# A change to a kernel

A Trainium2 kernel in raw Bass. Each change is traced through the code before it is run; then its result is given, and at the end why.

## The inputs

From the reference program:

~~~python
D_MODEL = 2048
BATCH = 1
SEQ = 512
DEPTH = 1
DEC_BATCH = 1
DEC_SEQ = 64
PAST_LEN = 256
CHUNK = 64
RMS_EPS = 1e-6
ROPE_BASE = 10000.0
MIX_WIDTH = D_MODEL
RET_WIDTH = MIX_WIDTH // 2
RET_HEADS = 8
RET_DV = RET_WIDTH // RET_HEADS
RET_DK = RET_DV
MLSTM_WIDTH = MIX_WIDTH - RET_WIDTH
MLSTM_HEADS = 4
MLSTM_DV = MLSTM_WIDTH // MLSTM_HEADS
MLSTM_DK = MLSTM_DV // 2
IN_SIZES = (RET_HEADS * RET_DK, RET_HEADS * RET_DK, RET_WIDTH, RET_WIDTH,
            MLSTM_HEADS * MLSTM_DK, MLSTM_HEADS * MLSTM_DK, MLSTM_WIDTH, MLSTM_WIDTH,
            MLSTM_HEADS, MLSTM_HEADS)
IN_COLS = sum(IN_SIZES)
PEER_HEADS = 8
PEER_QDIM = 256
N_KEYS = 128
N_EXPERTS = N_KEYS * N_KEYS
PEER_TOPK = 16
EXPERT_BLOCK = 128
PLE_DIM = 256
kernel_name = 'hymba_retention_mlstm_peer_stream_step'
_drawn_inputs = setup_inputs
def setup_inputs(seed: int = 0) -> dict:
    key = jax.random.key(seed)
    ks = jax.random.split(key, 32)
    def nrm(k, shape, scale):
        return scale * jax.random.normal(k, shape, jnp.float32)
    b_gates = jnp.concatenate([
        nrm(ks[10], (DEPTH, MLSTM_HEADS), 0.1),
        jnp.linspace(3.0, 6.0, MLSTM_HEADS, dtype=jnp.float32)[None, :] + nrm(ks[11], (DEPTH, MLSTM_HEADS), 0.1)],
        axis=-1)
    return {
        'x_prompt': nrm(ks[0], (BATCH, SEQ, D_MODEL), 1.0),
        'x_sample': nrm(ks[1], (DEC_BATCH, DEC_SEQ, D_MODEL), 1.0),
        'p_prompt': nrm(ks[2], (DEPTH, BATCH, SEQ, PLE_DIM), 1.0),
        'p_sample': nrm(ks[3], (DEPTH, DEC_BATCH, DEC_SEQ, PLE_DIM), 1.0),
        'state_ret': nrm(ks[4], (DEPTH, DEC_BATCH, RET_HEADS, RET_DK, RET_DV), 1.0),
        'state_mlstm_C': nrm(ks[5], (DEPTH, DEC_BATCH, MLSTM_HEADS, MLSTM_DK, MLSTM_DV), 0.5),
        'state_mlstm_n': nrm(ks[6], (DEPTH, DEC_BATCH, MLSTM_HEADS, MLSTM_DK), 0.5),
        'state_mlstm_m': nrm(ks[7], (DEPTH, DEC_BATCH, MLSTM_HEADS), 1.0),
        'g_mix': 1.0 + nrm(ks[8], (DEPTH, D_MODEL), 0.05),
        'w_in': nrm(ks[9], (DEPTH, D_MODEL, IN_COLS), D_MODEL ** -0.5),
        'b_gates': b_gates,
        'g_ret': 1.0 + nrm(ks[12], (DEPTH, RET_WIDTH), 0.05),
        'g_mlstm': 1.0 + nrm(ks[13], (DEPTH, MLSTM_WIDTH), 0.05),
        'w_out': nrm(ks[14], (DEPTH, MIX_WIDTH, D_MODEL), MIX_WIDTH ** -0.5),
        'g_ffn': 1.0 + nrm(ks[15], (DEPTH, D_MODEL), 0.05),
        'w_peer_q': nrm(ks[16], (DEPTH, D_MODEL, PEER_HEADS * PEER_QDIM), D_MODEL ** -0.5),
        'peer_keys1': nrm(ks[17], (DEPTH, N_KEYS, PEER_QDIM // 2), (PEER_QDIM // 2) ** -0.5),
        'peer_keys2': nrm(ks[18], (DEPTH, N_KEYS, PEER_QDIM // 2), (PEER_QDIM // 2) ** -0.5),
        'peer_u': nrm(ks[19], (DEPTH, N_EXPERTS, D_MODEL), D_MODEL ** -0.5),
        'peer_v': nrm(ks[20], (DEPTH, N_EXPERTS, D_MODEL), 0.5),
        'g_ple': 1.0 + nrm(ks[21], (DEPTH, D_MODEL), 0.05),
        'w_ple_gate': nrm(ks[22], (DEPTH, D_MODEL, D_MODEL), D_MODEL ** -0.5),
        'w_ple_proj': nrm(ks[23], (DEPTH, PLE_DIM, D_MODEL), PLE_DIM ** -0.5),
        'g_final': 1.0 + nrm(ks[24], (D_MODEL,), 0.05),
    }
def setup_inputs(seed=0):
    import zlib
    import numpy as np
    out = dict(_drawn_inputs(seed))
    spreads = {}
    factors = {'g_ple': 6.676}
    for name, (base, spread) in spreads.items():
        noise = np.random.default_rng([zlib.crc32(name.encode()), seed]).standard_normal(out[name].shape)
        drawn = base * np.exp(spread * noise) if base else spread * noise
        out[name] = __import__('jax').numpy.asarray(drawn.astype(out[name].dtype))
    for name, factor in factors.items():
        out[name] = (out[name] * factor).astype(out[name].dtype)
    return out
~~~

## The kernel

This version passes the check below. Parts that the changes do not touch are left out, as marked.

~~~python
from collections import Counter, deque
from contextlib import ExitStack
import numpy as np
import concourse.bass as bass
from concourse import mybir
F32 = mybir.dt.float32
U32 = mybir.dt.uint32
ALU = mybir.AluOpType
ACT = mybir.ActivationFunctionType
AX_X = mybir.AxisListType.X
P = 128
D = 2048
KT = D // P
PROMPT, SAMPLE = 512, 64
NB = PROMPT // P + 1
SB = NB - 1
# ... lines 17 to 28 left out
GROUPS = [[0], [1, 2], [3, SB]]
# ... lines 30 to 34 left out
DG = D // CG
G_RV, G_MK, G_MV, G_RG, G_MO = 6, 8, 10, 10, 12
IN_COL = [CG * i for i in range(6)] + [4 * RW + CG * i for i in range(4)] + [3 * RW, 3 * RW + CG] + [6 * RW, 6 * RW + CG]
EH, NKEY, TOPK = 8, 128, 16
HH = 2 * EH
NPICK = EH * TOPK
PAIRS = 4
PP = NPICK // PAIRS
PLE = 256
PK = PLE // P
GRP = 8
DEEP = 4
LAG = 12
ROWS = [NPICK // 2 if t == SB else NPICK for t in range(NB)]
ROW0 = [sum(ROWS[:t]) for t in range(NB)]
NROWS = sum(ROWS)
EMBEDS = [[0], [1, 2, 3], [SB]]
HALF = RD // 2
DENSE = [1, 2]
TOKENS = len(DENSE) * P
BATCH = 4
NBATCH = TOKENS // BATCH
# ... lines 57 to 68 stand in the diff
    return in_at(g, ZG) + 1 + CHAIN_AT[g][1] * x
def q_at(g, x):
    return out_at(g, DG) + CHAIN_AT[g][1] * x
# ... lines 72 to 83 stand in the diff
    return DENSE_AT[0] + DENSE_AT[1] * x
def embed_at(e, x):
    return EMBED_AT[e][0] + EMBED_AT[e][1] * x
PAIR_ROWS = [(0, 1, 16), (1, 1, 8), (2, 1, 5), (3, 1, 4), (4, 1, 3), (5, 3, 2), (8, 8, 1)]
NC = sum(n * w for _, n, w in PAIR_ROWS)
LOWEST = -3.0e38
FAR = 1.0e30
LOG_GAMMA = np.log(1.0 - 2.0 ** (-5.0 - np.arange(RH)))
M_FAR, M_ID, M_KEEP, M_FOLD = 0, P, 2 * P, 3 * P
M_IOTA = 4 * P
M_GAM = M_IOTA + P
M_ONE = M_GAM + 2 * 2 * RH
M_ROPE = M_ONE + 1
NMISC = M_ROPE + NB * RD
def constants():
    inv = np.float32(10000.0) ** (-np.arange(HALF, dtype=np.float32) / np.float32(HALF))
    pos = np.concatenate([np.arange(PROMPT), PAST + np.arange(SAMPLE), PAST + np.arange(SAMPLE)]).astype(np.float32)
    ang = (pos[:, None] * inv[None, :]).astype(np.float32)
# ... lines 102 to 115 left out
class Order:
    def __init__(self, nc, eng, name):
        self.eng, self.sem, self.n = eng, nc.alloc_semaphore(name), 0
    def did(self, ins):
        self.n += 1
        ins.then_inc(self.sem, 1)
    def wait(self):
        self.eng.wait_ge(self.sem, self.n)
class Beside:
    def __init__(self, program):
        self.program, self.at = program, -1e9
# ... lines 127 to 134 left out
def braid(*programs):
    live = [[-1e9, i, p] for i, p in enumerate(programs)]
    while live:
        first = min(live, key=lambda x: (x[0], x[1]))
        yield first[0]
        try:
            first[0] = max(first[0], next(first[2]))
        except StopIteration:
            live = [x for x in live if x is not first]
def gather_order():
    later = deque()
    for t in range(NB):
        for _ in range(3):
            if later and later[0][0] == "v":
                yield later.popleft()
        yield "c", t
        for u in range(ROW0[t], ROW0[t] + ROWS[t]):
            yield "u", u
            if t not in DENSE:
                later.append(("v", u))
            elif u % GRP == GRP - 1:
                later.append(("w", u // GRP))
            if later:
                what, x = later[0]
                if u >= (x if what == "v" else x * GRP) + LAG:
                    yield later.popleft()
    yield from later
def ring_plan():
# ... lines 163 to 170 stand in the diff
    return plan
def v_rows(x):
    return sum(max(0, min(x, ROW0[t] + ROWS[t]) - ROW0[t]) for t in range(NB) if t not in DENSE)
def block_of(row):
    return max(t for t in range(NB) if ROW0[t] <= row)
class Products:
    def __init__(self):
        self.use0, self.mm0, self.mm_after = {}, {}, []
        mm = 0
        order = []
        for g, grp in enumerate(GROUPS):
            order += [("in", g, ZG, len(grp)), ("out", g, DG, len(grp)), ("q", g, DG, 4)]
            if g == 1:
                order.append(("ple", 0, DG, len(EMBEDS[0])))
        order += [("ple", e, DG, len(EMBEDS[e])) for e in range(1, len(EMBEDS))]
        for what, g, groups, per in order:
            self.use0[what, g], self.mm0[what, g] = len(self.mm_after), mm
            for _ in range(groups):
# ... lines 189 to 197 left out
        for what, g in [("mix", 0), ("ffn", 0), ("mix", 1), ("ffn", 1), ("ple", 0), ("mix", 2), ("ffn", 2),
                        ("ple", 1), ("ple", 2)]:
# ... lines 200 to 216 left out
def build(nc, a, out):
    with ExitStack() as ctx:
        def sb(name, shape, dt=F32):
            return ctx.enter_context(nc.sbuf_tensor(name, shape, dt))
        def sem(name):
            return nc.alloc_semaphore(name)
        ring = sb("ring", [P, 8, D])
        arena = sb("arena", [P, 2 * D + 10240 + 2 * D])
# ... lines 225 to 229 left out
        eidx = sb("eidx", [P, 4, NPICK], U32)
# ... lines 231 to 256 left out
        iota, iota_p, one = misc[:, M_IOTA:M_IOTA + NC], misc[:, M_IOTA:M_IOTA + P], misc[:, M_ONE:M_ONE + 1]
        X0 = 2 * D
        X = arena[:, X0:X0 + 10240]
        B0 = X0 + 10240
        def hslot(t):
            at = (0, B0, B0 + D, 0, D)[t]
            return arena[:, at:at + D]
        def z(g, j, c0, c1):
# ... lines 265 to 268 left out
            return arena[:, at + c0:at + c1]
# ... lines 270 to 290 left out
            return z(g, 0, at, at + (blocks or n) * P)[0:MH, :]
        def v_mT(g):
            return heads(z(g, 0, Z_RK, Z_RV), 2 * MH)
        def v_C(g):
            return heads(z(g, 0, Z_RV, Z_MQ), MH)
        def v_qhT(g):
            return heads(z(g, 1, Z_RK, Z_RK + 512), MH)
        def v_smT(g):
            return heads(z(g, 1, Z_RK + 512, Z_RK + 1024), MH)
        def v_dw(g):
            return z(g, 1, Z_RV, Z_RV + 512)
        def v_mixT(g, j):
            return heads(z(g, j, Z_RK, Z_MQ), KT)
        def q_parts(g):
            n = len(GROUPS[g])
            big, small = (B0, D) if g == 0 else (X0, X0 + 5632)
            qT = arena[:, big:big + 4 * n * P].rearrange("p (c t) -> p c t", c=4)
            big += 4 * n * P
# ... lines 309 to 322 stand in the diff
        pin = ybuf[:, 0:3 * PLE].rearrange("p (b c) -> p b c", b=3)
        pT = X[:, 8192:8192 + 3 * PLE].rearrange("p (k t) -> p k t", k=PK)
        def gfin(e):
            return X[:, 0:D] if len(EMBEDS[e]) == 3 else X[:, 2 * D:3 * D]
        Wf = W[:, :, :].rearrange("p k c -> p (k c)")
        first_u, second_u = (Wf[:, x:x + TOKENS].bitcast(U32) for x in (0, TOKENS))
        first_f, second_f = Wf[:, 2 * TOKENS:3 * TOKENS], Wf[:, 3 * TOKENS:4 * TOKENS]
        indexT, weightT = Wf[:, 4 * TOKENS:6 * TOKENS], Wf[:, 6 * TOKENS:7 * TOKENS]
        def hot1(b):
            return Wf[:, 2048 + b % 2 * 512:2560 + b % 2 * 512].rearrange("p (t i) -> p t i", t=BATCH)
        def hot2(b):
            return Wf[:, 3072 + b % 2 * 512:3584 + b % 2 * 512].rearrange("p (t i) -> p t i", t=BATCH)
        def a_stage(b):
            return Wf[:, 4096 + b % 4 * 512:4608 + b % 4 * 512]
        def v_tiles(m):
            return (X[:, 0:VT * D] if m % 2 == 0 else Wf).rearrange("p (x d) -> p x d", x=VT)
        def a_chunk(c):
            at = actT[:, :, :].rearrange("p k t -> p (k t)")
# ... lines 341 to 345 left out
        grows, krows = ring[0:KT, 0, 0:4 * P], ring[:, 1, 0:2 * P]
# ... lines 347 to 359 left out
        misc_in, keys_in, gr_in, wg_in, m_in, nvs_in, sS_in, sC_in, s_out, c_out, n_out, m_out = (
            sem(x) for x in ("misc_in", "keys_in", "gains_in", "gate_w_in", "m_in", "nvs_in", "S_in", "C_in",
                             "S_out", "C_out", "n_out", "m_out"))
        x_in, hx_in = [sem("x_in0"), sem("x_in1")], [sem("hx_in0"), sem("hx_in1")]
        landed = [sem(f"w_landed{q}") for q in range(WQ)]
        used = [sem(f"w_used{q}") for q in range(WQ - 1)]
        mm = sem("products")
        z_taken, rg_taken, added, q_taken, scored, s_taken, sc_free = (
            sem(x) for x in ("z_taken", "rg_taken", "h_added", "q_taken", "scored", "s_taken", "sc_free"))
        g_t, g_c, k_t, k_c = sem("gains_turned"), sem("gains_copied"), sem("keys_turned"), sem("keys_copied")
        n_sq, n_ms, n_rt, n_rs, n_tr, n_cp, rsg_r = (
            sem("n_" + x) for x in ("squared", "mean", "rooted", "inverted", "turned", "copied", "decays"))
        g_mm, g_b, g_tr, g_row, r_dve, r_act, r_mm, r_cols = (
            sem("g_" + x) for x in ("mm", "biased", "turned", "rows", "rdve", "ract", "rmm", "cols"))
        roped, tq, te, ps_r, s_r, po_r, pu_r, su, o_c, sq_r, ms_r, rt_r, rd_r, or_n = (
            sem("r_" + x) for x in ("roped", "turned", "te", "scores", "masked", "out", "upd", "s_new", "out_c", "sq",
                                    "mean", "root", "inv", "normed"))
        tm, te_m, mxb, qh, th, te_h, wk, dwx, dwe, ps_m, s_m, po_m, pu_a, pu_b, cu_a, cu, sq_m, ms_m, rt_m, rd_m, om_c = (
            sem("l_" + x) for x in ("turned", "te", "max_bcast", "qhat", "turned_h", "te_h", "wkey", "dw_x", "dw", "scores",
# ... lines 379 to 385 stand in the diff
            sem("d_" + x) for x in ("split", "index_turned", "index_copied", "away", "hots1", "hots2", "a_mm", "a_copied", "a_turned",
                                    "a_turned_copied", "product", "added"))
        a_out = [sem(f"d_a_out{i}") for i in range(4)]
        chunk_in, tiles_in = [sem("d_chunk0"), sem("d_chunk1")], [sem("d_tiles0"), sem("d_tiles1")]
        u_used, v_used, gelud, weighted, g_in, c_ready, zeroed, folded, f_mm = (
            sem("x_" + x) for x in ("u_used", "v_used", "gelu", "weighted", "gain_in", "c_ready", "zeroed", "folded", "fold_mm"))
        p_in, wp_in, p_t, p_c, e_sig, e_proj, e_mul, e_add = (
            sem("e_" + x) for x in ("p_in", "wp_in", "p_turned", "p_copied", "sigmoid", "proj", "scaled", "added"))
        gf_in, f_sq, f_ms, f_rt, f_rs, y_ready, y_out = (
            sem("y_" + x) for x in ("gain_in", "squared", "mean", "rooted", "inverted", "ready", "out"))
        dve_o, act_o = Order(nc, nc.vector, "dve_order"), Order(nc, nc.scalar, "act_order")
        def load_w(sp, w, what, g, after_first=None):
            wv = w.rearrange("(k p) c -> p k c", p=P)
            for i in range(ZG if what == "in" else DG):
                U = prod.use0[what, g] + i
                c0 = IN_COL[i] if what == "in" else i * CG
                for q in range(WQ):
                    if U and q < WQ - 1:
                        sp.wait_ge(used[q], U)
                    elif U:
                        sp.wait_ge(mm, prod.mm_after[U - 1])
                    ks = slice(q * KQ, (q + 1) * KQ)
                    sp.dma_start(W[:, ks, :], wv[:, ks, c0:c0 + CG]).then_inc(landed[q], 16)
                if i == 0 and after_first:
                    after_first()
        def load_x(sp, t, dst, done):
            if t < SB:
                sp.dma_start(dst, a["x_prompt"][0, t * P:(t + 1) * P, :]).then_inc(done, 16)
            else:
                for c in range(2):
                    sp.dma_start(dst[c * SAMPLE:(c + 1) * SAMPLE, :], a["x_sample"][0]).then_inc(done, 16)
        def loads_of(j, g, first=0):
            return 16 * sum((2 if GROUPS[x][j] == SB else 1) for x in range(first, g + 1) if j < len(GROUPS[x]))
        def sp_chain(sp, g):
            grp, n, b0 = GROUPS[g], len(GROUPS[g]), blocks_before(g)
            if g == 1:
                sp.wait_ge(mm, prod.end("out", 0))
# ... lines 423 to 429 stand in the diff
            if g:
                sp.wait_ge(s_out, 16 * g)
                sp.dma_start(v_S(g).rearrange("p h v -> p (h v)"), s_keep).then_inc(sS_in, 16)
            def residual():
                if g:
                    sp.wait_ge(pt_r, 2 * (b0 + n))
                    sp.wait_ge(pt_m, 2 * (b0 + n))
                    for j, t in enumerate(grp):
                        load_x(sp, t, hslot(t), hx_in[j])
            load_w(sp, a["w_in"][0], "in", g)
            load_w(sp, a["w_out"][0], "out", g, residual)
            load_w(sp, a["w_peer_q"][0], "q", g)
        def sp_embed(sp, e):
# ... lines 443 to 449 stand in the diff
                sp.wait_ge(y_out, 16 * base)
            for j, t in enumerate(ts):
                if t < SB:
                    sp.dma_start(pin[:, j, :], a["p_prompt"][0, 0, t * P:(t + 1) * P, :]).then_inc(p_in, 16)
                else:
                    for c in range(2):
                        sp.dma_start(pin[c * SAMPLE:(c + 1) * SAMPLE, j, :], a["p_sample"][0, 0]).then_inc(p_in, 16)
            for k in range(PK):
                sp.dma_start(wp[:, k, :], a["w_ple_proj"][0, k * P:(k + 1) * P, :]).then_inc(wp_in, 16)
            if n < 3:
                load_final(sp, e)
            load_w(sp, a["w_ple_gate"][0], "ple", e)
            if n == 3:
                sp.wait_ge(e_proj, DG * (base + n))
                load_final(sp, e)
        def sp_dense(sp):
            for b in range(NBATCH):
                sp.wait_ge(a_c, b + 1)
# ... lines 468 to 474 stand in the diff
                if m * VT % CHUNK == 0:
                    c = m * VT // CHUNK
                    if c >= 2:
                        sp.wait_ge(at_tr, (c - 1) * CHUNK // VT)
                    for b in range(len(DENSE)):
                        sp.dma_start(a_chunk(c)[:, b, :], a_keep[b * P:(b + 1) * P, c * CHUNK * NKEY:(c + 1) * CHUNK * NKEY]
                                     ).then_inc(chunk_in[c % 2], 16)
                if m >= 2:
                    sp.wait_ge(d_done, 4 * (m - 1))
                for x in range(VT):
                    e0 = (m * VT + x) * NKEY
                    sp.dma_start(v_tiles(m)[:, x, :], a["peer_v"][0, e0:e0 + NKEY, :]).then_inc(tiles_in[m % 2], 16)
        def load_final(sp, e):
            sp.dma_start(gfin(e), a["g_final"].rearrange("(o d) -> o d", o=1).to_broadcast([P, D])).then_inc(gf_in, 16)
        def sync(sp):
            sp_chain(sp, 0)
            sp_chain(sp, 1)
# ... lines 492 to 502 left out
        def gpsimd(pool):
            for what, x in gather_order():
# ... lines 505 to 507 left out
                r = x - ROW0[t]
                ix = eidx[:, eslot(t), r:r + 1]
                slot, _, last = plan[what, x]
                if what == "u":
                    if t < SB and r % PP == 0:
                        pool.wait_ge(picked[t], r // PP + 1)
                    elif r == 0:
                        pool.wait_ge(picked[t], PAIRS)
# ... lines 516 to 520 left out
                elif last:
                    pool.wait_ge(v_used, v_rows(last[1]) + 1)
                pool.indirect_dma_start(ring[:, slot, :], None, a["peer_u" if what == "u" else "peer_v"][0], off(ix, 0)).then_inc(ring_in[slot], 16)
# ... lines 524 to 541 left out
        def pe_product(pe, what, g, n, lhs, room, at, side=None, after=None):
# ... lines 543 to 561 left out
        def pe_in(pe, g):
# ... lines 563 to 576 left out
            def room(i, j):
                if i >= 2 and G_RG <= i - 2 < G_MO:
                    pe.wait_ge(rg_taken, rg_count(g, i - 2, j))
                elif i >= 2:
# ... lines 581 to 583 left out
            side = pe_product(pe, "in", g, n, aT, room, at, braid(pe_rows(pe, g), pe_ret(pe, g), pe_mlstm(pe, g)))
# ... lines 585 to 601 left out
        def pe_ret(pe, g):
            grp, n, b0 = GROUPS[g], len(GROUPS[g]), blocks_before(g)
            for j, t in enumerate(grp):
                for f in range(2):
# ... lines 606 to 629 left out
                    elif g:
# ... lines 631 to 644 left out
        def pe_mlstm(pe, g):
            grp, n, b0 = GROUPS[g], len(GROUPS[g]), blocks_before(g)
            mT, qhT, smT, C = v_mT(g), v_qhT(g), v_smT(g), v_C(g)
            for j, t in enumerate(grp):
# ... lines 649 to 683 left out
                elif g:
# ... lines 685 to 756 left out
        def pe_scores(pe, g):
            n, b0 = len(GROUPS[g]), blocks_before(g)
            fresh = n * P - (SAMPLE if SB in GROUPS[g] else 0)
            qT = q_parts(g)[0]
            def score(i):
                for c in range(4):
                    x = HH * g + 4 * i + c
                    pe.wait_ge(q_taken, x + 1)
                    if i >= 2 and c % 2 == 0:
                        pe.wait_ge(s_taken, x - 8 + 2)
# ... lines 767 to 771 left out
            for i in range(DG):
                U = prod.use0["q", g] + i
                for q in range(WQ):
# ... lines 775 to 779 left out
                    for c in range(4):
                        if q == 0 and i >= 2 and c % 2 == 0:
                            pe.wait_ge(q_taken, HH * g + 4 * (i - 2) + c + 2)
# ... lines 783 to 795 left out
        def pe_build(pe):
            pe.wait_ge(q_taken, 3 * HH)
            pe.wait_ge(s_taken, 3 * HH)
            pe.wait_ge(split, 1)
# ... lines 800 to 844 left out
        def pe_embed(pe, e):
            ts, n, base = EMBEDS[e], len(EMBEDS[e]), embed_base(e)
            if e < 2:
                pe.wait_ge(q_taken, (2 + e) * HH)
                pe.wait_ge(s_taken, (2 + e) * HH)
# ... lines 850 to 860 left out
            pe.wait_ge(v_used, v_rows(ROW0[ts[-1]] + ROWS[ts[-1]]))
# ... lines 862 to 879 left out
            def room(i, j):
                if i >= 2:
                    pe.wait_ge(e_sig, DG * base + (i - 2) * n + j + 1)
                elif i and ts[-1] == SB:
                    pe.wait_ge(folded, 1)
            def after(i):
                for j in range(n):
                    if j:
                        pe.wait_ge(e_mul, DG * base + i * n + j)
                    elif i >= 2:
# ... lines 890 to 895 left out
        def tensor(pe):
# ... lines 897 to 905 left out
            for g in range(len(GROUPS)):
                if g == 1:
                    pe.wait_ge(q_taken, HH)
                    pe.wait_ge(s_taken, HH)
# ... lines 910 to 926 left out
        def act_in(act, g):
# ... lines 928 to 937 left out
            for j in range(n):
                junk = z(g, 0, 0, D) if g == 0 else xa(g, j)
                yield from act_rs(act, counts.stat["mix", g, j], xa(g, j), junk, at, 0.05)
            for i in range(ZG):
                for j in range(n):
# ... lines 943 to 952 left out
                    elif i < G_RG:
                        act.activation(dst, src, ACT.Identity, scale=rs).then_inc(z_taken, 1)
                    elif i < G_MO:
# ... lines 956 to 963 left out
        def act_rows(act, g):
# ... lines 965 to 967 left out
            act.copy(v_rowA(g), bank(6)[0:MH, 0:n * P]).then_inc(g_row, 1)
            act.copy(v_rowE(g, 1), bank(6)[0:MH, MAXB * P:MAXB * P + n * P]).then_inc(g_row, 1)
# ... lines 970 to 978 left out
        def act_ret(act, g):
            grp, n, b0 = GROUPS[g], len(GROUPS[g]), blocks_before(g)
            qkT, S = v_qkT(g), v_S(g)
            for j, t in enumerate(grp):
                for f in range(2):
# ... lines 984 to 987 left out
                    for s in range(2):
                        act.wait_ge(tq, 2 * r + s + 1)
                        act.copy(qkT[:, 4 * s:4 * s + 4, :], heads(bank(2 + s), 4)).then_inc(te, 1)
# ... lines 991 to 1001 left out
                    elif r == 2 * (b0 + n) - 1:
# ... lines 1003 to 1014 left out
                    act.copy(z(g, j, 4 * f * RD, 4 * (f + 1) * RD), bank(7)).then_inc(o_c, 1)
# ... lines 1016 to 1028 left out
        def act_mlstm(act, g):
# ... lines 1030 to 1037 left out
            for j, t in enumerate(grp):
# ... lines 1039 to 1043 left out
                for s in range(2):
                    act.wait_ge(tm, 2 * t + s + 1)
                    act.copy(mT[:, MH * s:MH * (s + 1), :], heads(bank(2 + s), MH)).then_inc(te_m, 1)
# ... lines 1047 to 1058 left out
                act.copy(v_qhT(g), heads(bank(2), MH)).then_inc(te_h, 1)
# ... lines 1060 to 1090 left out
                elif t == b0 + n - 1:
# ... lines 1092 to 1109 left out
                        dst = dst.rearrange("p (o l) -> p o l", o=2)
                    ins = act.activation(dst, src, ACT.Identity, scale=gT[:, 3, k:k + 1])
                ins.then_inc(done, 1)
            for j, t in enumerate(grp):
                yield in_at(g, ZG + 0.05 + 0.02 * j)
                if j == 0:
                    act.wait_ge(cu, b0 + n)
                for i in range(2):
                    act.wait_ge(pt_r, 2 * t + i + 1)
                    turned_tiles(j, t, 4 * i, (2, 6)[j] + i, mc_r)
            for half in (1, 2):
                for j, t in enumerate(grp):
                    yield out_at(g, 0.1 + 0.5 * (half - 1) + 0.02 * j)
                    if half == 1 and j == 0:
                        act.wait_ge(c_out, 16 * (4 if g == 2 else g + 1))
                    act.wait_ge(pt_m, 2 * b0 + (half - 1) * n + j + 1)
                    turned_tiles(j, t, RH + 4 * (half - 1), (2, 6)[j] + half - 1, mc_m)
        def act_scores(act, g):
# ... lines 1128 to 1134 stand in the diff
                    act_turned(act, "ffn", g, q, j, n, 1, (2, 6)[q % 2] + j)
            def exps():
# ... lines 1137 to 1143 stand in the diff
                for q in range(DG):
                    yield out_at(g, q + 1.6) if q < DG - 1 else q_at(g, 0.55)
                    turned(q)
                    if q == DG - 1:
                        act.wait_ge(added, DG * (b0 + n))
                        for j, t in enumerate(grp):
                            if j:
                                act.wait_ge(n_sq, counts.stat["ffn", g, j])
                            yield from act_rs(act, counts.stat["ffn", g, j], hslot(t), junk, lambda x: q_at(g, x), 0.6 + 0.1 * j)
                for i in range(DG):
                    done = HH * g + 4 * i
                    yield q_at(g, i + 1)
                    for c in range(4):
                        act.wait_ge(mm, prod.mm0["q", g] + 4 * i + (c | 1) + 1)
                        if i:
                            act.wait_ge(scored, done - 4 + c + 1)
                        src = bank(2 * (i % 2) + c // 2)[:, c % 2 * MAXB * P:c % 2 * MAXB * P + fresh]
                        if SB in grp:
                            act.copy(qT[:, c, fresh:n * P], src[:, fresh - SAMPLE:fresh])
                        act.copy(qT[:, c, 0:fresh], src).then_inc(q_taken, 1)
                    yield q_at(g, i + 1.4)
                    if i == 0:
                        act.wait_ge(n_rs, counts.stat["ffn", g, n - 1] + 1)
                    for c in range(4):
                        x = done + c
                        act.wait_ge(scored, done + (c | 1) + 1)
                        for j in range(n):
                            at = c % 2 * MAXB * P + j * P
# ... lines 1172 to 1178 stand in the diff
            act.copy(indexT, bank(6))
            act.copy(weightT, bank(7)[:, 0:TOKENS]).then_inc(index_c, 1)
            def hot(b):
                if b == 0:
                    act.wait_ge(index_c, 1)
                if b >= 2:
                    act.wait_ge(a_mm, b - 1)
                for x in range(BATCH):
                    t = b * BATCH + x
                    ins = act.activation(hot1(b)[:, x, :], iota_p, ACT.Abs, bias=indexT[:, t:t + 1], scale=-1.0)
                ins.then_inc(away, 1)
                act.wait_ge(away, b + 1)
                act.activation(hot1(b), hot1(b), ACT.Relu, bias=1.0, scale=-1.0).then_inc(hots1, 1)
            yield build_at(-0.8)
            hot(0)
            for b in range(NBATCH):
                if b + 1 < NBATCH:
                    yield build_at(b + 0.3)
                    hot(b + 1)
                yield build_at(b + 1.2)
                act.wait_ge(a_mm, b + 1)
                if b >= 4:
                    act.wait_ge(a_out[b % 4], 16 * (b // 4))
                act.copy(a_stage(b), bank(b % 4)).then_inc(a_c, 1)
        def act_dense(act):
            for m in range(NVG):
                yield dense_at(m - 1 + 0.3)
                act.wait_ge(at_tr, m + 1)
                if m >= 2:
                    act.wait_ge(d_done, 4 * (m - 1))
                act.copy(a_turned(m).rearrange("p b x t -> p b (x t)"), psum[:, 6:8, :]).then_inc(at_c, 1)
        def act_embed(act, e):
            ts, n, base = EMBEDS[e], len(EMBEDS[e]), embed_base(e)
            def at(x):
# ... lines 1213 to 1220 stand in the diff
            if ts[-1] != SB:
                if 1 in ts:
                    act.wait_ge(d_add, 4 * NVG)
                act.wait_ge(v_used, v_rows(ROW0[ts[-1]] + ROWS[ts[-1]]))
            for q in range(4):
                for j in range(n):
                    yield at(1 + 0.3 * q)
                    act_turned(act, "ple", e, q, j, n, 2, q if ts[-1] == SB else (q * n + j) % 6)
            for j, t in enumerate(ts):
                i = counts.stat["ple", e, j]
                if j:
                    act.wait_ge(n_sq, i)
                elif base:
                    act.wait_ge(y_out, 16 * base)
                if t == SB:
                    act.wait_ge(folded, 1)
                yield from act_rs(act, i, hslot(t), ybuf, at, 2.2 + 0.5 * j)
            for i in range(DG):
# ... lines 1239 to 1265 left out
        def act_chain(act, g):
            return braid(act_in(act, g), act_rows(act, g), act_ret(act, g), act_ret_norm(act, g), act_mlstm(act, g), act_mixed(act, g), act_scores(act, g))
# ... lines 1268 to 1275 left out
        def act_rows_gelu(act):
            for u in range(NROWS):
# ... lines 1278 to 1285 left out
                if u + 1 == ROW0[t] + ROWS[t] and t + 1 < NB:
                    load_gain(act)
        def scalar(act):
# ... lines 1289 to 1291 left out
            for i, src in enumerate(["g_ret", "g_mlstm"]):
                act.dma_start(ring[RH * i:RH * (i + 1), 0, 3 * P:4 * P], a[src][0].rearrange("(k p) -> k p", p=P)).then_inc(gr_in, 16)
# ... lines 1294 to 1302 left out
            act.copy(gT[:, :, :].rearrange("p i k -> p (i k)"), bank(7)[:, 0:4 * KT]).then_inc(g_c, 1)
            act.wait_ge(g_c, 1)
            act.wait_ge(k_t, 1)
            act.copy(keysT[:, :], bank(6)[:, 0:2 * P]).then_inc(k_c, 1)
            act.wait_ge(misc_in, 16)
            Beside(braid(act_rows_gelu(act), act_chain(act, 0), act_chain(act, 1), act_embed(act, 0), act_chain(act, 2),
                         act_sample_states(act), act_finals(act), act_build(act), act_dense(act), act_embed(act, 1), act_embed(act, 2))).finish()
        def dve_in(dve, g):
# ... lines 1311 to 1313 left out
            for j, t in enumerate(grp):
                i = counts.stat["mix", g, j]
                yield from dve_rs(dve, i, at, 0.07)
# ... lines 1317 to 1445 left out
        def dve_mlstm(dve, g):
# ... lines 1447 to 1449 left out
            for j, t in enumerate(grp):
# ... lines 1451 to 1503 left out
                elif j == 0 and g:
                    dve.wait_ge(sC_in, 16 * g)
                elif t:
# ... lines 1507 to 1548 left out
        def dve_out(dve, g):
            grp, n, b0 = GROUPS[g], len(GROUPS[g]), blocks_before(g)
            for i in range(DG):
                for j, t in enumerate(grp):
                    yield out_at(g, i + 1) + 0.02 * j
                    if i == 0 and g:
                        dve.wait_ge(hx_in[j], loads_of(j, g, 1))
                    elif i == 0:
                        dve.wait_ge(x_in[j], loads_of(j, g))
                    dve.wait_ge(mm, prod.mm0["out", g] + i * n + j + 1)
                    hc = hslot(t)[:, i * CG:(i + 1) * CG]
                    dve.tensor_tensor(hc, bank(4 * (i % 2) + j), hc, ALU.add).then_inc(added, 1)
            for j in range(n):
                yield from dve_rs(dve, counts.stat["ffn", g, j], lambda x: q_at(g, x), 0.62 + 0.1 * j)
        def sixteen(dve, vals, idx, src, spare):
            o = dve_o
            o.did(dve.max(vals[:, 0:8], src))
            o.wait()
            o.did(dve.max_index(idx[:, 0:8], vals[:, 0:8], src))
            o.did(dve.match_replace(spare, vals[:, 0:8], src, LOWEST))
            o.wait()
            o.did(dve.max(vals[:, 8:16], spare))
            o.wait()
            return dve.max_index(idx[:, 8:16], vals[:, 8:16], spare)
# ... lines 1573 to 1595 stand in the diff
                o.did(dve.tensor_copy(ti, topi))
                o.wait()
                ib = ti.rearrange("p (h t) k -> p h t k", t=2)
                o.did(dve.tensor_scalar(ib[:, :, 0, :], ib[:, :, 0, :], float(NKEY), None, ALU.mult))
                o.wait()
                for src, dst in ((tb, cand), (ib, cidx)):
                    c0 = 0
                    for r0, rows_, w in PAIR_ROWS:
                        if rows_ == 1:
                            oo = dst[:, :, c0:c0 + w]
                            y1 = src[:, :, 0, r0:r0 + 1].to_broadcast([P, 2, w])
                            y2 = src[:, :, 1, 0:w]
                        else:
                            oo = dst[:, :, c0:c0 + rows_ * w].rearrange("p h (n w) -> p h n w", n=rows_)
                            y1 = src[:, :, 0, r0:r0 + rows_].rearrange("p h (n o) -> p h n o", o=1).to_broadcast([P, 2, rows_, w])
                            y2 = src[:, :, 1, 0:w].rearrange("p h (o w) -> p h o w", o=1).to_broadcast([P, 2, rows_, w])
                        o.did(dve.tensor_tensor(oo, y1, y2, ALU.add))
                        c0 += rows_ * w
                    yield pick_at(g, i, j, 0.4)
                for e in range(2):
                    o.wait()
                    o.did(sixteen(dve, best[:, e, :], besti[:, e, :], cand[:, e, :], cand2))
                    yield pick_at(g, i, j, 0.48 + 0.06 * e)
                o.wait()
                if x >= 2:
                    dve.wait_ge(exd, x - 1)
                dve.tensor_tensor(sm, best, best[:, :, 0:1].to_broadcast([P, 2, TOPK]), ALU.subtract).then_inc(exq, 1)
                o.did(dve.tensor_copy(bestf, parts["besti"].bitcast(U32)))
                for e in range(2):
                    yield pick_at(g, i, j, 0.65 + 0.12 * e)
                    o.wait()
                    bf = bestf[:, e * TOPK:(e + 1) * TOPK].rearrange("p (k o) -> p k o", o=1)
                    io = iota.rearrange("p (o c) -> p o c", o=1)
                    o.did(dve.tensor_tensor(hot, bf.to_broadcast([P, TOPK, NC]), io.to_broadcast([P, TOPK, NC]), ALU.is_equal))
                    o.wait()
                    o.did(dve.tensor_tensor(hot, hot, cidx[:, e:e + 1, :].to_broadcast([P, TOPK, NC]), ALU.mult))
                    o.wait()
                    o.did(dve.tensor_reduce(ef[:, e * TOPK:(e + 1) * TOPK], hot, AX_X, ALU.add))
# ... lines 1634 to 1637 left out
                o.did(dve.tensor_copy(eidx[:, es, mine], ef))
                dve.wait_ge(exd, x + 1)
                o.did(dve.tensor_reduce(sums[:, 0:2], sm, AX_X, ALU.add))
                o.wait()
                o.did(dve.reciprocal(sums[:, 2:4], sums[:, 0:2]))
                o.wait()
                ins = dve.tensor_tensor(gate[:, es, mine].rearrange("p (h k) -> p h k", k=TOPK), sm,
                                        sums[:, 2:4].rearrange("p (h o) -> p h o", o=1).to_broadcast([P, 2, TOPK]), ALU.mult)
                if t == SB and i == PAIRS - 1:
# ... lines 1647 to 1651 left out
                ins.then_inc(picked[t], 1)
        def dve_build(dve):
# ... lines 1654 to 1656 left out
            dve.wait_ge(weighted, (ROW0[DENSE[-1]] + ROWS[DENSE[-1]]) // GRP)
# ... lines 1658 to 1663 left out
            dve.tensor_copy(second_f, second_u).then_inc(split, 1)
# ... lines 1665 to 1689 left out
        def dve_embed(dve, e):
# ... lines 1691 to 1698 left out
            for j in range(n):
                yield from dve_rs(dve, counts.stat["ple", e, j], at, 2.22 + 0.5 * j)
# ... lines 1701 to 1722 left out
        def dve_chain(dve, g):
            return braid(dve_in(dve, g), dve_rows(dve, g), dve_rope(dve, g), dve_ret(dve, g), dve_ret_norm(dve, g),
                         dve_mlstm(dve, g), dve_gating(dve, g), dve_out(dve, g), dve_picks(dve, g))
        def dve_gather(dve):
            last = 0
            for what, x in gather_order():
                if what == "c":
                    g = max(k for k in range(len(GROUPS)) if x in GROUPS[k])
                    i = counts.stat["ffn", g, GROUPS[g].index(x)]
                    yield ROW0[x] - 0.2
# ... lines 1733 to 1741 left out
                if what == "w":
# ... lines 1743 to 1745 left out
                    mine = gate[:, eslot(t), x * GRP - ROW0[t]:(x + 1) * GRP - ROW0[t]]
# ... lines 1747 to 1750 left out
                slot, arrival, _ = plan[what, x]
                if what == "u":
                    last = x
                    yield x
                    dve.wait_ge(ring_in[slot], 16 * arrival)
                    if c == 0 and n >= DEEP:
                        dve.wait_ge(gelud, n - DEEP + 1)
                    row = ring[:, slot, :]
                    dve.tensor_tensor_reduce(row, row, cx[:, :], 1.0, 0.0, ALU.mult, ALU.add,
                                             dots[:, n % DEEP, c:c + 1]).then_inc(u_used, 1)
                else:
                    yield last + 0.5
                    if c == 0:
                        dve.wait_ge(gelud, n + 1)
                        dve.tensor_tensor(wts[:, n % DEEP, :], gel[:, n % DEEP, :], gate[:, eslot(t), x - ROW0[t]:x - ROW0[t] + GRP],
                                          ALU.mult).then_inc(weighted, 1)
                        dve.wait_ge(weighted, n + 1)
                    dve.wait_ge(ring_in[slot], 16 * arrival)
                    if v_rows(x):
                        dve.wait_ge(v_used, v_rows(x))
                    dve.scalar_tensor_tensor(out=hslot(t), in0=ring[:, slot, :], scalar=wts[:, n % DEEP, c:c + 1],
                                             in1=hslot(t), op0=ALU.mult, op1=ALU.add).then_inc(v_used, 1)
        def vector(dve):
            dve.wait_ge(misc_in, 16)
            Beside(braid(dve_gather(dve), dve_chain(dve, 0), dve_chain(dve, 1), dve_embed(dve, 0), dve_chain(dve, 2),
# ... lines 1776 to 1788 left out
def kernel(**inputs):
    import concourse.bacc as bacc
    from concourse.bass_utils import run_bass_kernel_spmd
# ... lines 1792 to 1801 left out
    return tuple(r.results[0][f"out_{name}"] for name, _ in _OUTS)
~~~

## The check

Each version is built for the chip and then run in the instruction-level simulator with its race detector on. The run must end, and the outputs must be finite and agree with the reference within bounds. A version can fail by a data race, a semaphore race, a deadlock, NaN or inf, wrong values, a read of memory that it has not written, or a refusal by the build. The simulator fills memory that was never written with NaN and refuses most reads of bytes that still belong to an earlier tile. The race detector takes semaphore waits and drains, with what follows from them, as order. Queue order serves between TensorE's matmuls and transposes, except in the row-tile case below; on another engine it does not order a compute instruction's write after an earlier compute instruction's read, whatever the distance. It also counts as data races, when nothing orders them, two engines on one PSUM bank and 32-partition quadrant, reads included; two matmuls from different row tiles of one tiling mode into one bank and quadrant; and two Pool instructions in which different Q7 cores both read or both write the same 16 partitions, the cores being counted from each operand's start partition. A wait on an engine's compute instruction covers its earlier compute instructions. Most reads of SBUF or PSUM bytes last written under another tensor's name are refused, padding included.

## Change 1, to the kernel above

~~~diff
--- before.py
+++ after.py
@@ -57,12 +57,13 @@
 VT = 4
 NVG = NKEY // VT
 CHUNK = 8
-WIDE = (144, 384)
-CHAIN_AT = {0: (-89, 4.0), 1: (12, 4.7), 2: (172, 8.2)}
-EMBED_AT = {0: (143, 1.7), 1: (556, 0.55), 2: (700, 1.0)}
+ALONE = (144, 384)
+CHAIN_AT = {0: (-89, 4.0), 1: (12, 4.7), 2: (168, 8.2)}
+EMBED_AT = {0: (141, 1.6), 1: (548, 1.15), 2: (700, 1.0)}
 PICK_STEP = {1: 4.0, 2: 9.0}
-BUILD_AT = (398, 0.36)
-DENSE_AT = (425, 4.05)
+LATE_PICKS = {1: (150, 22.0), 2: (430, 18.0)}
+BUILD_AT = (390, 0.36)
+DENSE_AT = (417, 4.0)
 def in_at(g, x):
     return CHAIN_AT[g][0] + 5 + CHAIN_AT[g][1] * x
 def out_at(g, x):
@@ -72,12 +73,11 @@
 def pick_at(g, i, j, x):
     if g == 0:
         return q_at(0, 1.5 + x) if i == 0 else 11 * (i - 1) + 11 * x
-    return q_at(g, 1.5) + PICK_STEP[g] * (pick_turns(g).index((i, j)) + x)
+    if j == 0:
+        return q_at(g, 1.5) + PICK_STEP[g] * (i + x)
+    return LATE_PICKS[g][0] + LATE_PICKS[g][1] * (i + x)
 def pick_turns(g):
-    n = len(GROUPS[g])
-    if g == 2:
-        return [(i, j) for j in range(n) for i in range(PAIRS)]
-    return [(i, j) for i in range(PAIRS) for j in range(n)]
+    return [(i, j) for j in range(len(GROUPS[g])) for i in range(PAIRS)]
 def build_at(x):
     return BUILD_AT[0] + BUILD_AT[1] * x
 def dense_at(x):
@@ -163,8 +163,12 @@
     plan, last, arrivals = {}, {}, Counter()
     for what, x in gather_order():
         if what in "uv":
-            wide = what == "u" and WIDE[0] <= x < WIDE[1]
-            slot = x % 8 if wide else x % 4 + (4 if what == "v" else 0)
+            if x < ALONE[0]:
+                slot = x % 4 + (4 if what == "v" else 0)
+            elif x < ALONE[1]:
+                slot = x % 6
+            else:
+                slot = x % 3 + (3 if what == "v" else 0)
             arrivals[slot] += 1
             plan[what, x] = (slot, arrivals[slot], last.get(slot))
             last[slot] = (what, x)
@@ -309,14 +313,20 @@
             sc = arena[:, big:big + HH * n * P].rearrange("p (x t) -> p x t", x=HH)
             big += HH * n * P
             return qT, sc, big, small
-        def pick_parts(g):
-            _, _, big, small = q_parts(g)
+        late = ring[:, 6:8, :].rearrange("p s d -> p (s d)")
+        late_sc = late[:, 0:HH * P].rearrange("p (x t) -> p x t", x=HH)
+        def pick_parts(g, j):
+            home = late if j else arena
+            if j:
+                big, small = HH * P, HH * P + P + 4 * NC
+            else:
+                _, _, big, small = q_parts(g)
             sizes = [("sc2", P, big), ("cand", 2 * NC, big + P), ("cidx", 2 * NC, big + P + 2 * NC)]
             for name, size in [("hot", TOPK * NC), ("cand2", NC), ("top", 4 * TOPK), ("topi", 4 * TOPK), ("ti", 4 * TOPK),
                                ("best", PP), ("besti", PP), ("bestf", PP), ("sm0", PP), ("sm1", PP), ("ef", PP), ("sums", 4)]:
                 sizes.append((name, size, small))
                 small += size
-            return {name: arena[:, at:at + size] for name, size, at in sizes}
+            return {name: home[:, at:at + size] for name, size, at in sizes}
         wp = X[:, 0:2 * D].rearrange("p (k d) -> p k d", k=PK)
         ybuf = X[:, 3 * D:4 * D]
         third = X[:, 2 * D:3 * D].rearrange("p (k t) -> p k t", k=KT)
@@ -379,7 +389,7 @@
                                     "masked", "out", "upd_a", "upd_b", "c_new_a", "c_new", "sq", "mean", "root", "inv", "out_c"))
         sgd, ob_r, ob_m, pt_r, pt_m, mc_r, mc_m = (
             sem("b_" + x) for x in ("sig_r", "obuf_r", "obuf_m", "turned_r", "turned_m", "copied_r", "copied_m"))
-        exq, exd = sem("exp_ready"), sem("exp_done")
+        exq, exd, moved = sem("exp_ready"), sem("exp_done"), sem("scores_moved")
         picked = [sem(f"picked{t}") for t in range(NB)]
         ring_in = [sem(f"ring_in{i}") for i in range(8)]
         split, index_t, index_c, away, hots1, hots, a_mm, a_c, at_tr, at_c, d_done, d_add = (
@@ -423,7 +433,7 @@
                 sp.wait_ge(n_sq, counts.stat["ffn", 0, 0] + 1)
             if g == 2:
                 sp.wait_ge(picked[1], PAIRS)
-                sp.wait_ge(picked[2], PAIRS)
+                sp.wait_ge(moved, 1)
                 sp.wait_ge(y_out, 16)
             for j, t in enumerate(grp):
                 load_x(sp, t, xa(g, j), x_in[j])
@@ -443,7 +453,7 @@
             ts, n, base = EMBEDS[e], len(EMBEDS[e]), embed_base(e)
             if e == 0:
                 sp.wait_ge(picked[1], PAIRS)
-                sp.wait_ge(picked[2], PAIRS)
+                sp.wait_ge(moved, 1)
             elif e == 1:
                 sp.wait_ge(d_done, 4 * NVG)
             else:
@@ -468,7 +478,7 @@
                 sp.dma_start(a_keep[b * BATCH:(b + 1) * BATCH, :].rearrange("t (i k) -> i t k", i=NKEY),
                              a_stage(b).rearrange("p (t k) -> p t k", t=BATCH)).then_inc(a_out[b % 4], 16)
             sp.wait_ge(picked[3], PAIRS)
-            sp.wait_ge(picked[SB], PAIRS)
+            sp.wait_ge(moved, 2)
             for i in range(4):
                 sp.wait_ge(a_out[i], 16 * NBATCH // 4)
             for m in range(NVG):
@@ -1128,7 +1138,6 @@
             grp, n, b0 = GROUPS[g], len(GROUPS[g]), blocks_before(g)
             fresh = n * P - (SAMPLE if SB in grp else 0)
             qT, sc, _, _ = q_parts(g)
-            parts = pick_parts(g)
             junk = X[:, 8192:10240]
             def turned(q):
                 for j in range(n):
@@ -1137,7 +1146,7 @@
                 for at, (i, j) in enumerate(pick_turns(g)):
                     yield pick_at(g, i, j, 0.62)
                     x = PAIRS * b0 + at
-                    s = parts[f"sm{x % 2}"]
+                    s = pick_parts(g, j)[f"sm{x % 2}"]
                     act.wait_ge(exq, x + 1)
                     act.activation(s, s, ACT.Exp).then_inc(exd, 1)
             def scores():
@@ -1172,7 +1181,15 @@
                             ins = act.activation(sc[:, 4 * i + c, j * P:(j + 1) * P], bank(4 + 2 * (i % 2) + c // 2)[:, at:at + P], ACT.Identity,
                                                  scale=rs_of("ffn", g, j))
                         ins.then_inc(s_taken, 1)
-            yield from braid(scores(), exps())
+            def move():
+                yield LATE_PICKS[g][0] - 9
+                act.wait_ge(s_taken, HH * (g + 1))
+                if g == 1:
+                    act.wait_ge(v_used, v_rows(ROW0[1]))
+                else:
+                    act.wait_ge(picked[2], PAIRS)
+                act.copy(late_sc, sc[:, :, P:2 * P]).then_inc(moved, 1)
+            yield from braid(scores(), exps(), move()) if g else braid(scores(), exps())
         def act_build(act):
             yield build_at(-1)
             act.wait_ge(index_t, 1)
@@ -1213,8 +1230,8 @@
                 return embed_at(e, x)
             yield at(0)
             if e < 2:
-                for t in GROUPS[e + 1]:
-                    act.wait_ge(picked[t], PAIRS)
+                act.wait_ge(picked[GROUPS[e + 1][0]], PAIRS)
+                act.wait_ge(moved, e + 1)
             act.wait_ge(n_sq, counts.stat["ple", e, 0])
             act.wait_ge(p_t, e + 1)
             act.copy(pT[:, :, 0:n * P], psum[:, 6:8, 0:n * P]).then_inc(p_c, 1)
@@ -1573,23 +1590,25 @@
         def dve_picks(dve, g):
             grp, n, b0 = GROUPS[g], len(GROUPS[g]), blocks_before(g)
             o = dve_o
-            _, sc, _, _ = q_parts(g)
-            parts = pick_parts(g)
-            def split(name, **dims):
-                return parts[name].rearrange("p (a b) -> p a b", **dims)
-            sc2, cand2, hot = parts["sc2"], parts["cand2"], split("hot", a=TOPK)
-            top, topi, ti = split("top", a=4), split("topi", a=4).bitcast(U32), split("ti", a=4)
-            cand, cidx = split("cand", a=2), split("cidx", a=2)
-            best, besti, ef = split("best", a=2), split("besti", a=2).bitcast(U32), parts["ef"]
-            bestf, sums = parts["bestf"], parts["sums"]
             for at, (i, j) in enumerate(pick_turns(g)):
                 t, x = grp[j], PAIRS * b0 + at
+                parts, sc = pick_parts(g, j), late_sc if j else q_parts(g)[1]
+                def split(name, **dims):
+                    return parts[name].rearrange("p (a b) -> p a b", **dims)
+                sc2, cand2, hot = parts["sc2"], parts["cand2"], split("hot", a=TOPK)
+                top, topi, ti = split("top", a=4), split("topi", a=4).bitcast(U32), split("ti", a=4)
+                cand, cidx = split("cand", a=2), split("cidx", a=2)
+                best, besti, ef = split("best", a=2), split("besti", a=2).bitcast(U32), parts["ef"]
+                bestf, sums = parts["bestf"], parts["sums"]
                 sm = split(f"sm{x % 2}", a=2)
                 for c in range(4):
                     yield pick_at(g, i, j, 0.08 * c)
                     o.wait()
-                    dve.wait_ge(s_taken, HH * g + 4 * i + c + 1)
-                    o.did(sixteen(dve, top[:, c, :], topi[:, c, :], sc[:, 4 * i + c, j * P:(j + 1) * P], sc2))
+                    if j:
+                        dve.wait_ge(moved, g)
+                    else:
+                        dve.wait_ge(s_taken, HH * g + 4 * i + c + 1)
+                    o.did(sixteen(dve, top[:, c, :], topi[:, c, :], sc[:, 4 * i + c, 0:P], sc2))
                 yield pick_at(g, i, j, 0.32)
                 tb = top.rearrange("p (h t) k -> p h t k", t=2)
                 o.wait()
~~~

### Trace

1. Hunks in order.
   - Constants: `WIDE` becomes `ALONE`, chains 2 and embeds 0 and 1 move, build starts at 390, dense at 417 with step 4.0, and `LATE_PICKS` is new.
   - `pick_at`/`pick_turns`: for g > 0, j is now the outer loop, and j = 1 runs at `LATE_PICKS` times.
   - `ring_plan`: new slot formula; slots 6 and 7 go unused from row 144.
   - `pick_parts(g, j)`: j = 1 scratch and scores live in ring slots 6 and 7 (`late`, `late_sc`).
   - New semaphore `moved`.
   - `sp_chain(2)` and `sp_embed(0)`: `picked[2]` becomes `moved` 1.
   - `sp_dense`: `picked[SB]` becomes `moved` 2.
   - `act_scores`: new `move()`, a copy of `sc[:, :, P:2P]` to `late_sc`.
   - `act_embed`: waits `picked` of j = 0 and `moved` e+1.
   - `dve_picks`: views are built per turn; j = 1 waits `moved`.

2. Does the late scratch fit? `NC` = 16+8+5+4+3+6+8 = 50. `late` has 4096 words per partition. Scores take 16*128 = 2048, `sc2` ends at 2176, and `cand` and `cidx` end at 2376, which equals `HH * P + P + 4 * NC`. Then hot 800, cand2 50, three of 64, six of 32 and sums 4 end at 3614. It fits without overlap.

3. Are slots 6 and 7 really free? `ROW0` = 0, 128, 256, 384, 512. In `gather_order`, u 127 pops v 115. The next block head pops v 116 to 118, and u 131 to 139 pop v 119 to 127. All v of block 0 therefore come before row 144, with slot `x % 4 + 4`. After that u uses `x % 6` up to 383, then u uses 0..2 and v uses 3..5. The last user of slot 7 is v 127. `act.wait_ge(v_used, v_rows(ROW0[1]))` is 128, so its read is complete before the copy. DVE's own writes into slots 6 and 7 follow `dve.wait_ge(moved, g)`, hence follow those reads too.

4. Can three slots per kind starve the gather from row 384? From row 387, u x reuses the slot of u x-3, and v x that of v x-3; the first three rows of each kind reuse slots of u 378 to 383. Pool and DVE walk the same `gather_order`. v x is issued no earlier than u x+12, past the end of its group of 8, so its gelu needs no later u. The u-side slot wait is in left-out lines 516 to 520; the v-side is `v_rows(last[1]) + 1`. Nothing cyclic is visible.

5. Move for g = 1. Its time is 150 - 9 = 141. `act_embed(0)` also begins at 141 + 0 and waits `moved` 1 on the same engine. `braid` picks `min` by (time, index). In `scalar`, `act_chain(act, 1)` has index 2 and `act_embed(act, 0)` index 3, so the tie goes to the chain and the copy is issued first. Within chain 1, the exps for j = 0 end near 109.65 + 4*3.62 = 124 and the next is at 163.6, so nothing pushes the move past 141. DVE reaches v 127 at 139.5, and its gelu group 15 is complete after row 127. This closes on the index order, narrowly.

6. Scores before the copy: `act.wait_ge(s_taken, HH * (g + 1))` is 32 for g = 1 and 48 for g = 2, which covers every write of `sc`. For g = 2 the copy overwrites `late_sc`, last read by the DVE picks of block 2; `act.wait_ge(picked[2], PAIRS)` covers those. `exq`/`exd` use x = 4*b0 + at in the same turn order on both engines: block 1 has x 4..7, block 2 x 8..11, block 3 x 12..15, SB x 16..19. They agree.

7. Move for g = 2 against the dense phase. The copy is issued at 430 - 9 = 421. `sp_dense` now has `sp.wait_ge(picked[3], PAIRS)`, then `sp.wait_ge(moved, 2)`, and only afterwards the loop over m, which loads `a_chunk(c)` and increments `chunk_in[c % 2]`. Who increments `moved` to 2? Only `act.copy(late_sc, ...)` of g = 2, on ACT.

8. What does ACT issue before 421? `act_build` ends at build_at(63 + 1.2) = 390 + 0.36*64.2 = 413.1. `act_dense` for m = 0 yields `dense_at(m - 1 + 0.3)` = 417 + 4.0*(-0.7) = 414.2. It then issues `act.wait_ge(at_tr, m + 1)`, that is `at_tr` ≥ 1. Since 414.2 < 421, the braid places this wait ahead of the move. Could something bring the move forward? `first[0] = max(first[0], next(first[2]))` only delays. Could `act_dense` be pushed later? It is its own program in the outer braid with 414.2 as its first yield, so no.

9. Can `at_tr` reach 1 without the SP loads? The PE lines that increment it are left out. The printed uses bind it to the chunks: `sp.wait_ge(at_tr, (c - 1) * CHUNK // VT)` guards refilling chunk c, with CHUNK // VT = 2 per chunk, and `act.copy(a_turned(m)...)` takes the turned tiles out of PSUM after it. So the first `at_tr` is the turning of `a_chunk(0)`, data that only the SP loop loads from `a_keep`. The cycle is: ACT at `at_tr` ≥ 1, PE at chunk 0, SP at `moved` ≥ 2, and the `moved` increment behind ACT's wait. The Trainium skill describes ScalarE's queue as strict FIFO, so the copy cannot pass the blocked wait.

10. Was this wait harmless before? The old `picked[SB]` needed exps of the last turn: q_at(2, 1.5) = 337.9, plus 9*7.62, about 406.5. That was ahead of the old dense_at(-0.7) = 425 - 2.8 = 422.2. Now the needed event sits at 421 while dense has moved to 414.2, so the margin is negative.

11. Remaining places. `act_embed(1)` at 548 waits `moved` 2, behind the move; no cycle of its own. `sp_chain(2)` overwrites block 1 scores after `picked[1]` and `moved` 1, which cover both readers of `sc`. `act.copy` has SBUF operands of equal shape [128, 16, 128], legal for ScalarE.

12. Weighing: no race or wrong operand shows up earlier. The wait order in steps 7 to 9 does not depend on timing, because the ACT stream is fixed at build. The forecast is that the run stops at the start of the dense phase, with ACT, PE and SP each waiting on the next. The only reservation is the unseen PE line behind `at_tr`.

Verdict before the run: it deadlocks (chance of passing: 4 in 100).

### Result

The version deadlocked.

~~~text
DeadlockException: Deadlock detected!
simulate(): machine quiescent with 7 timeline(s) still parked — deadlock:
  Core 0: PE waits for SP, SP waits for ACT, ACT waits for PE.
  Core 0: PE is stuck at I-5431 (EventSemaphore, just before kernel.py:836): d_chunk0 (Sem224) is 0 and must be >= 32. SP I-772 (DMACopy, kernel.py:490) would add 16, but comes 2 instructions after I-770, where SP is stuck; 15 more instructions would add to it.
  Core 0: SP is stuck at I-770 (EventSemaphore, just before kernel.py:490): scores_moved (Sem194) is 1 and must be >= 2. ACT I-9615 (TensorCopy, kernel.py:1191) would add 1, but comes 5 instructions after I-9607, where ACT is stuck.
  Core 0: ACT is stuck at I-9607 (TensorCopy, kernel.py:1226): d_a_turned (Sem216) is 0 and must be >= 1. PE I-5439 (Matmult, kernel.py:836) would add 1, but comes 8 instructions after I-5431, where PE is stuck; 31 more instructions would add to it.
  Core 0: DVE is stuck at I-14088 (TensorTensor, kernel.py:1708): d_product (Sem218) is 0 and must be >= 1. PE I-5459 (Matmult, kernel.py:852) would add 1, but comes 26 instructions after I-5431, where PE is stuck; 127 more instructions would add to it.
  Core 0: PL is stuck at I-18232 (RegisterMove, just before kernel.py:533): x_v_used (Sem229) is 150 and must be >= 151. DVE I-14091 (TensorScalarPtr, kernel.py:1790) would add 1, but comes 2 instructions after I-14088, where DVE is stuck; 169 more instructions would add to it.
~~~

## Trying a fix

Steps 7 to 9 of the trace found this cycle: PE needs `d_chunk0` at 32, SP holds at `scores_moved` 1 of 2, and ACT holds at `d_a_turned` 0, five instructions before the copy. The repair tried here issues that copy before `act_dense` first waits, at 414.2.

~~~diff
--- before.py
+++ after.py
@@ -1183,5 +1183,5 @@
                         ins.then_inc(s_taken, 1)
             def move():
-                yield LATE_PICKS[g][0] - 9
+                yield min(LATE_PICKS[g][0] - 9, dense_at(-1))
                 act.wait_ge(s_taken, HH * (g + 1))
                 if g == 1:
~~~

For g = 2 the copy moves from 421 to 413, before the first dense wait at 414.2; g = 1 stays at 141. Its own waits are due earlier: `s_taken` 48 near 358 and `picked[2]` near 238, so no new cycle is expected there. Pick times and memory homes stay as they were. The remaining risk is the SB picks, which now run from 430 to 502 among dense waits whose lines are partly left out; the first fault could have hidden trouble there. Chance of passing: 82 in 100.

The patched version passed the check.

The run confirms that the copy at 413 breaks the cycle; the patched version was not run on a chip. The patch cures the fault: every wait on `moved` stays, and late picks and dense start keep their times. The 358 in the forecast rests on an unprinted `ZG`, taken as 14, and an unprinted `CG`, taken as 512. Starting `DENSE_AT` above 423.8 would also place the copy first, but would give up most of the earlier dense start, which was 425 before the change.

## Why change 1 failed

The deciding rule comes from code and skill page: the braid fixes ACT's order at build, and the ScalarE queue is strict FIFO. Before the change, SP's wait hung on `picked[SB]`, whose last exp was placed near 406.5 and whose picks ended at 409.9, both ahead of the first dense wait at 422.2. A chip would hang on the same cycle (not run).

The trace in hindsight. Steps 7 to 9 decided it.

Step 4 is false in "v x is issued no earlier than u x+12". At a block head `for _ in range(3)` pops without the `LAG` test, as step 3 itself found: v 118 goes out right after u 127, that is x+9. Its group of 8 ends at 119. The head of block 4 likewise puts v 502 right after u 511, and the final `yield from later` issues v 564 to 575 after u 575; each follows the end of its group, so the conclusion stands.

Step 9 inferred the PE increment of `at_tr` from its printed uses, its own lines being left out; PE I-5439 behind I-5431 confirms it. Step 4 left the u-side slot wait open; the patched version keeps that plan and passes, which settles it for the simulator. scores_moved at 1 shows the first move of step 5 ran.

To carry over. When a wait is changed to a semaphore raised by an instruction placed by a schedule time, compare that time with the times of the same engine's earlier waits, and check whether any of them needs the waiter's later work.
